# A change to a kernel

A Trainium2 kernel in raw Bass. Each change is traced through the code before it is run; then its result is given, and at the end why.

## The inputs

From the reference program:

~~~python
D_MODEL = 1024
BATCH = 1
SEQ = 512
DEPTH = 2
HEAD_DIM = 64
D_MIX = D_MODEL
DIFF_WIDTH = D_MIX // 2
DIFF_HEADS = DIFF_WIDTH // (2 * HEAD_DIM)
SWA_WIDTH = D_MIX - DIFF_WIDTH
SWA_HEADS = SWA_WIDTH // HEAD_DIM
SWA_KV_HEADS = 2
SWA_GROUP = SWA_HEADS // SWA_KV_HEADS
WINDOW = 128
BLOCK = 128
ROPE_THETA = 10000.0
D_FF = -(-8 * D_MODEL // (3 * 256)) * 256
EPS = 1e-6
NEG = -1e30
DQ_DIFF = DIFF_HEADS * 2 * HEAD_DIM
DK_DIFF = DIFF_HEADS * 2 * HEAD_DIM
DV_DIFF = DIFF_HEADS * 2 * HEAD_DIM
DQ_SWA = SWA_HEADS * HEAD_DIM
DK_SWA = SWA_KV_HEADS * HEAD_DIM
DV_SWA = SWA_KV_HEADS * HEAD_DIM
SPLITS = tuple(np.cumsum([DQ_DIFF, DK_DIFF, DV_DIFF, DQ_SWA, DK_SWA])[:].tolist())
D_IN_PROJ = DQ_DIFF + DK_DIFF + DV_DIFF + DQ_SWA + DK_SWA + DV_SWA
kernel_name = "hymba_diffattn_swa_sink_sandwich_adaln"
_drawn_inputs = setup_inputs
def setup_inputs(seed: int = 0) -> dict:
    key = jax.random.key(seed)
    ks = jax.random.split(key, 20)
    f32 = jnp.float32
    nrm = lambda k, shape, s: jax.random.normal(k, shape, f32) * s
    gain = lambda k, shape: 1.0 + 0.02 * jax.random.normal(k, shape, f32)
    return {
        "x": nrm(ks[0], (BATCH, SEQ, D_MODEL), 1.0),
        "c": nrm(ks[1], (BATCH, D_MODEL), 1.0),
        "ada_w": nrm(ks[2], (DEPTH, D_MODEL, 6 * D_MODEL), 0.5 * D_MODEL ** -0.5),
        "ada_b": nrm(ks[3], (DEPTH, 6 * D_MODEL), 0.02),
        "g_mix_pre": gain(ks[4], (DEPTH, D_MODEL)),
        "g_mix_post": gain(ks[5], (DEPTH, D_MODEL)),
        "g_ffn_pre": gain(ks[6], (DEPTH, D_MODEL)),
        "g_ffn_post": gain(ks[7], (DEPTH, D_MODEL)),
        "w_in": nrm(ks[8], (DEPTH, D_MODEL, D_IN_PROJ), D_MODEL ** -0.5),
        "lambda_q1": nrm(ks[9], (DEPTH, HEAD_DIM), 0.1),
        "lambda_k1": nrm(ks[10], (DEPTH, HEAD_DIM), 0.1),
        "lambda_q2": nrm(ks[11], (DEPTH, HEAD_DIM), 0.1),
        "lambda_k2": nrm(ks[12], (DEPTH, HEAD_DIM), 0.1),
        "subln_g": gain(ks[13], (DEPTH, 2 * HEAD_DIM)),
        "sinks": nrm(ks[14], (DEPTH, SWA_HEADS), 0.5),
        "w_out": nrm(ks[15], (DEPTH, D_MIX, D_MODEL), D_MIX ** -0.5),
        "w_gate": nrm(ks[16], (DEPTH, D_MODEL, D_FF), D_MODEL ** -0.5),
        "w_up": nrm(ks[17], (DEPTH, D_MODEL, D_FF), D_MODEL ** -0.5),
        "w_down": nrm(ks[18], (DEPTH, D_FF, D_MODEL), D_FF ** -0.5),
    }
def setup_inputs(seed=0):
    import zlib
    import numpy as np
    out = dict(_drawn_inputs(seed))
    spreads = {}
    factors = {'g_mix_pre': 6.206,
     'g_mix_post': 5.997,
     'g_ffn_pre': 5.162,
     'g_ffn_post': 6.918,
     'lambda_q1': 8.0,
     'lambda_k1': 3.756,
     'lambda_q2': 3.335,
     'lambda_k2': 2.902,
     'subln_g': 6.787,
     'sinks': 8.0}
    for name, (base, spread) in spreads.items():
        noise = np.random.default_rng([zlib.crc32(name.encode()), seed]).standard_normal(out[name].shape)
        drawn = base * np.exp(spread * noise) if base else spread * noise
        out[name] = __import__('jax').numpy.asarray(drawn.astype(out[name].dtype))
    for name, factor in factors.items():
        out[name] = (out[name] * factor).astype(out[name].dtype)
    return out
~~~

## The kernel

This version passes the check below. Parts that the changes do not touch are left out, as marked.

~~~python
from contextlib import ExitStack
import math
import concourse.bass as bass
from concourse import mybir
F32 = mybir.dt.float32
F32R = mybir.dt.float32r
BF16 = mybir.dt.bfloat16
ALU = mybir.AluOpType
ACT = mybir.ActivationFunctionType
AX_X = mybir.AxisListType.X
P = 128
NEG = -1e30
# ... lines 13 to 20 left out
STEPS = mixer_steps()
N_STEPS = len(STEPS)
N_DIFF = sum(kind == "diff" for kind, _, _ in STEPS)
N_SWA = N_STEPS - N_DIFF
def transition(post, pre, after, head=True, late_sum=False):
    tl = []
    for n in range(6):
        if post and n < 4:
            tl.append(("square_y", n, 0))
        if pre and 0 <= n - 1 < 4 and (head or n - 1 >= 2):
            tl.append(("square_x", n - 1, 0))
        if post and n < 4:
            tl.append(("update", n, 0))
        if late_sum and n == 0:
            tl.append(("late_sum", 4, 0))
        if pre and 0 <= n - 1 < 4 and (head or n - 1 >= 2):
            tl += [("norm", n - 1, 0), ("turn_x", n - 1, 0)]
        if pre and 0 <= n - 2 < 4:
            tl.append(("h", n - 2, 0))
            tl += after[n - 2]
    return tl
def into_mixer(post):
    def group(t):
        return [("group", 0, t), ("group_end", 0, t)]
# ... lines 45 to 59 stand in the diff
        out = []
        if is_step(n - 2):
            out.append(("probs", n - 2, 0))
# ... lines 63 to 86 left out
    def group(u, t, middle, end):
        if sums and u < 9:
            end = end + [("ada_sum", sums.pop(), 0)]
# ... lines 90 to 95 left out
        if t < ada_units.count(u):
            item = next(ada)
            tl.append(item)
            if item[0] == "ada_end" and item[2] == 3:
                sums.append(item[1])
# ... lines 101 to 108 left out
        before = {3: 1, 5: 2}.get(u)
# ... lines 110 to 126 left out
    while n < N_STEPS + 4:
        tl.extend(front(n) + back(n, LATE))
        n += 1
# ... lines 130 to 136 stand in the diff
                 w_gate, w_up, w_down, rope, out):
    _, SEQ, D = x.shape
    DEPTH = w_in.shape[0]
    F = w_gate.shape[2]
    T = SEQ // P
    K = D // P
    FB = F // P
# ... lines 144 to 148 left out
    U_FFN = 13
    U_DOWN = U_FFN + 2 * PAIRS
    UNITS = U_DOWN + PAIRS
    assert T == 4 and K == 8 and SH == 8 and UNITS % 2 == 0 and PAIRS == 11
    LAM_INIT = [0.8 - 0.6 * math.exp(-0.3 * layer) for layer in range(DEPTH)]
    GAINS = 2 * K + 1
    SMALL = 16 * (3 * DEPTH + 6)
    PROLOGUE = ([("square_x", 0, 0), ("norm", 0, 0), ("turn_x", 0, 0),
                 ("square_x", 1, 0), ("norm", 1, 0), ("turn_x", 1, 0)]
# ... lines 158 to 167 stand in the diff
            if kind == "group_end" and a == 12 and b == 3:
                behind = True
            elif behind and kind == "square_y":
                stage = 1
            yield kind, a, b, stage
    with ExitStack() as ctx:
        def sb(name, shape, dt=F32):
            return ctx.enter_context(nc.sbuf_tensor(name, shape, dt))
        def sem(name):
            return ctx.enter_context(nc.semaphore(name))
        x_sb = sb("x_sb", [P, T, D])
        hT_hi = sb("hT_hi", [P, K, SEQ], F32R)
        hT_lo = sb("hT_lo", [P, K, SEQ], F32R)
# ... lines 181 to 186 left out
        ada_raw = sb("ada_raw", [P, K, 256])
        ada_bias = sb("ada_bias", [P, 256])
        ada_acc = sb("ada_acc", [P, 1024])
        gg = sb("gg", [P, 2, D])
# ... lines 191 to 200 left out
        c_sb = sb("c_sb", [P, 3, K])
        gain_rows = sb("gain_rows", [DEPTH * GAINS, P])
        gain = sb("gain", [P, DEPTH, GAINS])
        mod = sb("mod", [P, DEPTH, 4, K])
# ... lines 205 to 224 left out
        silu = scr[:, 0, :].rearrange("p (f n) -> p f n", f=2)
        lam_v = probsT[:, :].rearrange("p (q l n) -> p q l n", q=4, l=DEPTH)
        first_bias = scr[:, :, :].rearrange("p s n -> p (s n)")
        ps = ctx.enter_context(nc.psum_tensor("ps", [P, 8, 512], F32))
        BS, BT, BO = 4, 6, 7
# ... lines 230 to 236 left out
        gg_in = [sem(f"gg_in{s}") for s in range(2)]
# ... lines 238 to 249 left out
        x_updated = sem("x_updated")
# ... lines 251 to 260 left out
        turn_free = sem("turn_free")
# ... lines 262 to 272 left out
        oT_hi_ready = sem("oT_hi_ready")
        ada_done = sem("ada_done")
        late_summed = sem("late_summed")
# ... lines 276 to 282 stand in the diff
        g_lo_done = sem("g_lo_done")
        out_done = sem("out_done")
        turn_use = {"gains": 1}
        for layer in range(DEPTH):
            for kind, a, b in timeline(layer):
                if kind in ("turn_qk", "turn_o", "probs"):
                    turn_use[layer, kind, a, b] = len(turn_use) + 1
# ... lines 290 to 300 stand in the diff
            n = u // 2 + 1 + sum(v % 2 == u % 2 and v <= u for v in (3, 4, 7, 8))
            return 16 * ((UNITS // 2 + 2) * layer + n)
        CHUNK_OF = {0: 0, 2: 1, 4: 2, 6: 3, 8: 4}
        BARE = (1, 3, 5, 7, 9, 10, 11)
        def wait_unit_end(eng, layer, u):
# ... lines 306 to 315 left out
            elif u < U_DOWN:
                done = FB * layer + 2 * ((u - U_FFN) // 2) + 2
                eng.wait_ge(up_ready if (u - U_FFN) % 2 else gate_ready, done)
# ... lines 319 to 324 left out
        def into(layer, stage):
            return 4 * (2 * layer + stage)
        ROTATIONS = [(layer, chunk, t) for layer in range(DEPTH) for chunk in (0, 1, 2, 4) for t in range(T)]
# ... lines 328 to 331 left out
        def step_keys(n):
            kind, i, _ = STEPS[n]
# ... lines 334 to 336 left out
        def mixer_parts(layer, u):
            if u == 0:
                return [(rows(w_in[layer], 0, K)[:, :, 2048:2304], 0, K, 256)]
# ... lines 340 to 358 left out
        def _(sp):
            def slot_free(layer, u):
                g = UNITS * layer + u
                if g >= 2:
                    sp.wait_ge(lo_done, 2 * (g - 1))
            def load_unit(layer, u):
                slot_free(layer, u)
                for src, at, blocks, cols in mixer_parts(layer, u):
                    dst = slot(w_raw, u)[:, at:at + blocks * cols].rearrange("p (k n) -> p k n", n=cols)
                    sp.dma_start(dst, src).then_inc(unit_in[u % 2], 16)
            def load_ada(layer, col, done):
                sp.wait_ge(ada_done, done)
# ... lines 371 to 376 stand in the diff
            for b in range(8):
                if b >= 5:
                    sp.wait_ge(ada_done, b - 4)
                dst = wide[:, (b % 5) * UNIT:(b % 5 + 1) * UNIT].rearrange("p (k n) -> p k n", k=K)
                sp.dma_start(dst, ada_w[0].rearrange("(p k) n -> p k n", k=K)[:, :, 256 * b:256 * (b + 1)])\
                    .then_inc(ada_in[b % 5], 16)
                if b == 0:
                    sp.wait_ge(consts, 1)
                    sp.dma_start(first_bias[0:1, :], ada_b[0:1, 0:2048]).then_inc(first_bias_in, 16)
                    for layer in range(DEPTH):
                        r = GAINS * layer
                        sp.dma_start(gain_rows[r:r + K, :], g_mix_pre[layer].rearrange("(k p) -> k p", p=P)).then_inc(small_in, 16)
                        sp.dma_start(gain_rows[r + K:r + 2 * K, :], g_ffn_pre[layer].rearrange("(k p) -> k p", p=P))\
                            .then_inc(small_in, 16)
                        sp.dma_start(gain_rows[r + 2 * K:r + GAINS, :], subln_g[layer:layer + 1, :]).then_inc(small_in, 16)
                    for q, v in enumerate((lambda_q1, lambda_q2, lambda_k1, lambda_k2)):
                        sp.dma_start(lam_v[:, q], v.partition_broadcast(P)).then_inc(small_in, 16)
                    sp.dma_start(sink[:, 0, :], sinks.rearrange("l h -> (l h)").partition_broadcast(P)).then_inc(small_in, 16)
                    sp.dma_start(rope_sb[:, :, :], rope.rearrange("(t p) n -> p t n", p=P)).then_inc(small_in, 16)
                if b == 4:
                    for t in range(2, T):
                        sp.dma_start(x_sb[:, t, :], x[0, t * P:(t + 1) * P, :]).then_inc(x_in[t], 16)
                    load_unit(0, 0)
            load_unit(0, 1)
            for layer in range(DEPTH):
                load_unit(layer, 2)
                for kind, a, b in MIXER[layer]:
                    if kind == "split" and b == 0 and a + 1 < U_FFN:
                        load_unit(layer, a + 1)
# ... lines 406 to 415 stand in the diff
                    sp.dma_start(dst, rows(w[layer], 0, K)[:, :, bass.ds(p * 256, 256)]).then_inc(unit_in[u % 2], 16)
                g0 = UNITS * layer + U_FFN
                load_gate_up(w_gate, U_FFN, 0, 2 * (g0 - 1))
                for p0, pairs, ahead, j, blocks in FFN_PAIRS:
                    with sp.Fori(0, pairs) as i:
                        load_gate_up(w_up, U_FFN + 1, i + p0, i * 4 + 2 * (g0 + 2 * p0))
                        load_gate_up(w_gate, U_FFN, i + (p0 + 1), i * 4 + 2 * (g0 + 2 * p0 + 1))
                        if layer + ahead < DEPTH:
# ... lines 424 to 429 stand in the diff
                    dst = slot(w_raw, u).rearrange("p (k n) -> p k n", k=2)
                    sp.dma_start(dst, w_down[layer, bass.ds(d * 256, 256), :].rearrange("(k p) n -> p k n", p=P))\
                        .then_inc(unit_in[u % 2], 16)
                g0 = UNITS * layer + U_DOWN
                load_down(U_DOWN, 0, 2 * (g0 - 1))
                with sp.Fori(0, 4) as i:
# ... lines 436 to 442 stand in the diff
                    load_unit(layer + 1, 0)
                    load_unit(layer + 1, 1)
            for t in range(T):
                sp.wait_ge(x_updated, 8 * DEPTH - 4 + t + 1)
                sp.dma_start(out[0, t * P:(t + 1) * P, :], x_sb[:, t, :]).then_inc(out_done, 16)
            sp.wait_ge(out_done, 16 * T)
        @block.gpsimd
        def _(pool):
            chain = [0]
            def link(ins):
                chain[0] += 1
                ins.then_inc(pool_chain, 1)
                pool.wait_ge(pool_chain, chain[0])
            pool.memset(first_bias, 0.0).then_inc(consts, 1)
            pool.memset(ada_bias[:, :], 0.0).then_inc(consts, 1)
            link(pool.memset(ident[:, :], 0.0))
# ... lines 459 to 461 left out
            link(pool.memset(pw[:, :], -0.5))
            link(pool.memset(ident_b[:, :], 0.0))
            pool.affine_select(out=ident_b[:, :], in_=ident_b[:, :], compare_op=ALU.not_equal, fill=1.0, base=0,
                               pattern=[[-1, P]], channel_multiplier=1).then_inc(consts, 1)
            link(pool.memset(mask[:, :, :], 0.0))
# ... lines 467 to 470 left out
            def inverse_root(out_ap, in_ap, op, operand, n):
                link(pool.tensor_scalar(in_ap, in_ap, operand, EPS, op, ALU.add))
                return pool.tensor_tensor(out_ap, in_ap, pw[:, 0:n], ALU.pow)
            def item(layer, kind, a, b, stage):
                if kind == "square_y":
                    pool.wait_ge(y_squared, into(layer, stage) - 4 + a + 1)
                    inverse_root(rstd[:, a, 0:1], ssq[:, a, 0:1], ALU.add, ssq[:, a, 1:2], 1).then_inc(y_rstd, 1)
                if kind == "square_x":
                    pool.wait_ge(x_squared, into(layer, stage) + a + 1)
                    inverse_root(rstd[:, a, 1:2], ssq[:, a, 2:3], ALU.mult, 1.0, 1).then_inc(x_rstd, 1)
                if kind == "finish_diff":
                    pool.wait_ge(od_squared, 8 * layer + 4 * b + a + 1)
                    link(inverse_root(dsq[:, 1, :], dsq[:, 0, :], ALU.mult, 1.0 / P, 2))
                    pool.tensor_tensor(dsq[:, 2, :], dsq[:, 1, :], zinv[:, a % 2, 2 * b:2 * b + 2], ALU.mult)\
                        .then_inc(od_scale, 1)
# ... lines 486 to 491 left out
        def _(act):
# ... lines 493 to 500 left out
            def item(layer, kind, a, b, stage):
                if kind == "split":
                    split_hi(layer, a, b)
                if kind == "square_y":
                    n = into(layer, stage) + a
                    act.wait_ge(y_ready, n - 3)
                    if a >= 2:
                        if layer < DEPTH:
                            act.wait_ge(xT_ready, n - 1)
                        else:
                            act.wait_ge(x_updated, n - 5)
                    for half in range(2):
                        ins = act.activation(work[:, a % 2, 512 * half:512 * (half + 1)], ps[:, a + 4 * half, :],
                                             ACT.Square, scale=D ** -0.5, accum_out=ssq[:, a, half:half + 1])
                    ins.then_inc(y_squared, 1)
                if kind == "square_x":
                    n = into(layer, stage) + a
# ... lines 518 to 521 left out
                    else:
                        act.wait_ge(x_updated, n - 3)
                    act.activation(work[:, a % 2, :], x_sb[:, a, :], ACT.Square, scale=D ** -0.5,
                                   accum_out=ssq[:, a, 2:3]).then_inc(x_squared, 1)
                if kind == "h":
                    n = into(layer, stage) + a + 1
# ... lines 528 to 537 stand in the diff
                                             bias=mod[:, layer, 2 * stage, k:k + 1],
                                             scale=mod[:, layer, 2 * stage + 1, k:k + 1])
                    ins.then_inc(h_ready, 1)
                if kind == "evac" and a in (0, 3):
# ... lines 542 to 546 left out
                if kind == "turn_qk":
                    act.wait_ge(turned, turn_use[layer, kind, a, b])
                    tok = slice(b * P, (b + 1) * P)
                    src = ps[:, BT, :].rearrange("p (j n) -> p j n", j=4)
                    if a == 0:
                        act.activation(ksT[:, tok], src[:, 0], ACT.Copy).then_inc(turn_free, 1)
                    elif a == 1:
                        act.activation(qsT[:, :, tok], src, ACT.Copy).then_inc(turn_free, 1)
                    else:
                        h0 = 0 if a == 2 else 2
                        act.activation(qdT[:, h0:h0 + 2, tok], src[:, 0:2], ACT.Copy)
                        act.activation(kdT[:, h0:h0 + 2, tok], src[:, 2:4], ACT.Copy).then_inc(turn_free, 1)
                if kind == "scores":
                    what, i, h = STEPS[a]
                    act.wait_ge(max_ready, step_count(layer, a))
                    if a >= 2:
                        act.wait_ge(turned, turn_use[layer, "probs", a - 2, 0])
                    for m in range(2):
# ... lines 565 to 568 left out
                        ins = act.activation(scr[:, a % 2, 512 * m:512 * m + step_keys(a)], ps[:, BS + m, 0:step_keys(a)],
                                             ACT.Exp, bias=bias, scale=SCALE, accum_out=total)
                    ins.then_inc(exp_ready, 1)
                if kind == "probs":
                    act.wait_ge(turned, turn_use[layer, kind, a, b])
# ... lines 574 to 576 left out
                    act.activation(probsT[:, 0:width], ps[:, BT, 0:width], ACT.Copy).then_inc(turn_free, 1)
                if kind == "sinks":
                    act.wait_ge(sink_sum, 4 * layer + a + 1)
                    act.activation(zinv[:, a % 2, :], zinv[:, a % 2, :], ACT.Exp).then_inc(sink_exp, 1)
                if kind == "finish_diff":
# ... lines 582 to 585 left out
                    for h in range(2):
                        head = 2 * b + h
                        ins = act.activation(squares[:, h, :], ps[:, BO, head * P:(head + 1) * P], ACT.Square,
                                             scale=zinv[:, a % 2, head:head + 1], accum_out=dsq[:, 0, h:h + 1])
                    ins.then_inc(od_squared, 1)
                if kind == "turn_o":
                    act.wait_ge(turned, turn_use[layer, kind, a, b])
                    tok = slice(a * P, (a + 1) * P)
                    src = ps[:, BT, :].rearrange("p (j n) -> p j n", j=4)
                    if b:
                        act.activation(hT_hi[:, 0:4, tok], src, ACT.Copy, scale=gain[:, layer, 2 * K:GAINS])\
# ... lines 597 to 600 left out
            act.activation(c_sb[:, 1, :], c_sb[:, 0, :], ACT.Exp, scale=-1.0).then_inc(c_exp, 1)
            for layer in range(DEPTH):
                for n_item, (kind, a, b, stage) in enumerate(stages(timeline(layer))):
                    item(layer, kind, a, b, stage)
# ... lines 605 to 618 stand in the diff
                    act.wait_ge(up_ready, i * 2 + (done + 2 * p0))
# ... lines 620 to 626 stand in the diff
                    half_hi(1, 1)
                for p0, pairs, _, _, _ in FFN_PAIRS:
                    skip = int(p0 == 0)
                    with act.Fori(0, pairs - skip) as i:
                        pair_hi(i, p0 + skip)
                def down_hi(i, d):
                    for half in range(2):
                        half_hi(U_DOWN + d, half)
                    s = 2 * (d % 2)
                    act.activation(gT_hi[:, s:s + 2, :], wide[:, bass.ds(i * 1024 + d * 1024, 1024)]
# ... lines 637 to 643 stand in the diff
                wait_unit_end(act, layer, U_DOWN - 1)
                act.wait_ge(unit_in[(U_DOWN + 1) % 2], loads_landed(layer, U_DOWN + 1))
                down_hi(0, 1)
# ... lines 647 to 654 left out
                if layer + 1 < DEPTH:
                    split_hi(layer + 1, 0, 0)
                    split_hi(layer + 1, 0, 1)
            for kind, a, b in transition(True, False, None):
                item(DEPTH, kind, a, b, 0)
        @block.tensor
        def _(pe):
# ... lines 662 to 665 left out
            def take_bank(use):
                if use > 1:
                    pe.wait_ge(turn_free, use - 1)
            def sum_columns(bank):
                for k in range(K):
# ... lines 671 to 673 left out
            def ada_sum(layer, j):
                pe.wait_ge(ada_done, ada_count(layer, j, 3))
# ... lines 676 to 680 left out
                else:
                    take_bank(turn_use[layer, j, 0])
                    sum_columns(BT).then_inc(turned, 1)
            def group(layer, u, t, half):
# ... lines 685 to 687 left out
                if u == 0:
                    pe.wait_ge(h_split, into(layer, 0) + t + 1)
# ... lines 690 to 695 left out
                elif u <= 8:
                    first = u % 2 == 1
# ... lines 698 to 711 left out
                elif u <= 10:
                    bank = t + 4 * (u - 9)
                    if half == 0 and u == 9:
                        pe.wait_ge(rotated, rotation(layer, 4, t) + 1)
                        if t == 0:
                            pe.wait_ge(turn_free, turn_use[layer, "turn_o", 3, 0])
                    elif half == 0 and t == 0:
                        pe.wait_ge(exp_ready, step_count(layer, N_STEPS - 1))
                    elif half == 0 and t == 2:
                        pe.wait_ge(turn_free, turn_use[layer, "turn_o", 3, 1])
# ... lines 722 to 728 left out
                else:
                    if half == 0 and t == 0 and u == 11:
                        pe.wait_ge(turn_free, turn_use[layer, "turn_o", 3, 1])
# ... lines 732 to 740 left out
            def block_product(bank, u, f, tok, ready):
                for k in range(K):
                    at = slice(256 * k + P * f, 256 * k + P * (f + 1))
                    ins = product(ps[:, bank, tok], slot(w_hi, u)[:, at], slot(w_lo, u)[:, at],
                                  hT_hi[:, k, tok], hT_lo[:, k, tok], k == 0, k == K - 1)
                if ready is not None:
                    ins.then_inc(ready, 1)
            def item(layer, kind, a, b, stage):
                if kind == "late_sum":
                    pe.wait_ge(ada_done, ada_count(layer, a, 3))
# ... lines 751 to 758 stand in the diff
                                           work[:, a % 2, k * P:(k + 1) * P], ident[:, :])
                    ins.then_inc(xT_ready, 1)
                if kind == "ada_sum":
# ... lines 762 to 764 left out
                if kind == "gate_half":
                    if a == 0:
                        pe.wait_ge(lo_done, 2 * (UNITS * layer + U_FFN + 1))
                    pe.wait_ge(h_split, into(layer, 1) + 2 * (a + 1))
# ... lines 769 to 771 left out
                if kind == "turn_qk":
                    take_bank(turn_use[layer, kind, a, b])
# ... lines 774 to 776 left out
                    for j, s in enumerate(src):
                        ins = pe.transpose(ps[:, BT, j * P:(j + 1) * P], s, ident[:, :])
                    ins.then_inc(turned, 1)
                if kind == "scores":
                    what, i, h = STEPS[a]
                    chunk = 1 if what == "swa" else 2 if h < 2 else 4
                    pe.wait_ge(turn_free, turn_use[layer, "turn_qk", chunk, i])
# ... lines 784 to 800 left out
                if kind == "probs":
# ... lines 802 to 807 left out
                    blocks = step_keys(a) // P
# ... lines 809 to 814 left out
                if kind == "values":
                    what, i, h = STEPS[a]
                    pe.wait_ge(turn_free, turn_use[layer, "probs", a, 0])
                    blocks = step_keys(a) // P
# ... lines 819 to 854 left out
            pe.transpose(ps[:, BT, 0:n_rows], gain_rows[:, :], ident[0:n_rows, 0:n_rows]).then_inc(turned, 1)
            for layer in range(DEPTH):
                for kind, a, b, stage in stages(timeline(layer)):
                    item(layer, kind, a, b, stage)
                done = FB * layer
                g0 = UNITS * layer + U_FFN
                def up_unit(i, p0, free):
                    pe.wait_ge(lo_done, i * 4 + 2 * (g0 + 2 * p0 + 2))
                    for f in range(2):
                        if free:
                            pe.wait_ge(gated, i * 2 + (done + 2 * p0 - 1 + f))
                        block_product(2 + f, U_FFN + 1, f, slice(0, SEQ), up_ready)
                def pair(i, p0):
                    pe.wait_ge(lo_done, i * 4 + 2 * (g0 + 2 * p0 + 1))
                    for f in range(2):
                        pe.wait_ge(gate_free, i * 2 + (done + 2 * p0 - 1 + f))
                        block_product(f, U_FFN, f, slice(0, SEQ), gate_ready)
                    up_unit(i, p0, True)
                up_unit(0, 0, False)
                for p0, pairs, ahead, j, _ in FFN_PAIRS:
                    skip = int(p0 == 0)
                    with pe.Fori(0, pairs - skip) as i:
                        pair(i, p0 + skip)
                    if layer + ahead < DEPTH:
                        ada_sum(layer + ahead, j)
                pair(0, 10)
                g0 = UNITS * layer + U_DOWN
                def down_unit(i, d, by_tile=False):
# ... lines 883 to 888 left out
                    for k, half, t in order:
                        if d == 0 and k == 0 and half == 0:
                            pe.wait_ge(gated, done + FB)
# ... lines 892 to 894 left out
                                      rhs512(w_hi, u, 2 * k + half), rhs512(w_lo, u, 2 * k + half),
                                      d == 0 and k == 0, d == PAIRS - 1 and k == 1)
                        if by_tile and (k, half) == (1, 0):
# ... lines 898 to 904 stand in the diff
                    down_unit(i * 2, 1)
                    down_unit(i * 2, 2)
                down_unit(0, 9)
                down_unit(0, 10, by_tile=True)
        @block.vector
        def _(dve):
            chain = [0]
            def link(ins, i=None):
                chain[0] += 1
                ins.then_inc(dve_chain, 1)
                dve.wait_ge(dve_chain, chain[0] if i is None else i + chain[0])
# ... lines 916 to 922 left out
            def ada_block(raw, bias, acc, i=None, rows=range(K)):
                for k in rows:
                    ins = dve.scalar_tensor_tensor(out=acc, in0=raw[:, k, :], scalar=c_sb[:, 2, k:k + 1],
                                                   in1=bias if k == 0 else acc, op0=ALU.mult, op1=ALU.add)
                    if k < K - 1:
                        link(ins, i)
                if rows[-1] == K - 1:
                    ins.then_inc(ada_done, 1)
            def scale_out(layer, stage, bank):
                return dve.scalar_tensor_tensor(out=mod[:, layer, 2 * stage + 1, :], in0=ps[:, bank, 0:K], scalar=1.0,
                                                in1=gain[:, layer, stage * K:(stage + 1) * K], op0=ALU.add, op1=ALU.mult)
            def ada_out(layer, j):
                s = 2 * (j // 3)
                if j in (2, 5):
                    dve.wait_ge(gg_in[j // 3], 16 * (layer + 1))
                    for half in range(2):
                        col = slice(512 * half, 512 * (half + 1))
                        dve.wait_ge(turned, turn_use[layer, j, half])
                        dve.tensor_tensor(gg[:, j // 3, col], ps[:, BT, :], gg[:, j // 3, col], ALU.mult)\
                            .then_inc(turn_free, 1)
                    return
                dve.wait_ge(turned, turn_use[layer, j, 0])
# ... lines 945 to 951 stand in the diff
                if kind in ("ada", "ada_end"):
                    if layer == 0 and a < 2:
                        n = 4 * a + b
                        if kind == "ada":
# ... lines 956 to 958 left out
                        raw = wide[:, (n % 5) * UNIT:(n % 5 + 1) * UNIT].rearrange("p (k n) -> p k n", k=K)
                        bias = first_bias[:, 256 * n:256 * (n + 1)]
                    else:
                        if kind == "ada":
                            dve.wait_ge(ada_block_in, 32 * (ada_count(layer, a, b) - 8))
                        raw, bias = ada_raw[:, :, :], ada_bias[:, :]
                    ada_block(raw, bias, ada_acc[:, 256 * b:256 * (b + 1)], rows=range(4) if kind == "ada" else range(4, K))
                if kind == "ada_sum":
                    ada_out(layer, a)
                if kind == "late_sum":
                    dve.wait_ge(late_summed, layer + 1)
                    scale_out(layer, 1, BS).then_inc(late_mod_ready, 1)
                if kind == "update":
                    gate = 1 - stage
                    dve.wait_ge(y_rstd, into(layer, stage) - 4 + a + 1)
                    w = work[:, a % 2, :]
                    for half in range(2):
                        col = slice(512 * half, 512 * (half + 1))
                        ins = dve.scalar_tensor_tensor(out=w[:, col], in0=ps[:, a + 4 * half, :], scalar=rstd[:, a, 0:1],
                                                       in1=gg[:, gate, col], op0=ALU.mult, op1=ALU.mult)
                    link(ins)
                    dve.tensor_tensor(x_sb[:, a, :], x_sb[:, a, :], w, ALU.add).then_inc(x_updated, 1)
                if kind == "norm":
                    dve.wait_ge(x_rstd, into(layer, stage) + a + 1)
                    dve.tensor_scalar(work[:, a % 2, :], x_sb[:, a, :], rstd[:, a, 1:2], None, ALU.mult)\
                        .then_inc(xn_ready, 1)
                if kind == "h":
                    dve.wait_ge(h_ready, into(layer, stage) + a + 1)
# ... lines 987 to 991 left out
                if kind == "evac" and a != 3:
# ... lines 993 to 997 left out
                    if r >= 2:
                        dve.wait_ge(turned, turn_use[ROTATIONS[r - 2][0], "turn_qk", ROTATIONS[r - 2][1], ROTATIONS[r - 2][2]])
# ... lines 1000 to 1016 left out
                    dve.tensor_tensor(to, own, crossed, ALU.add).then_inc(rotated, 1)
# ... lines 1018 to 1029 left out
                if kind == "combine":
                    _, i, h = STEPS[a]
# ... lines 1032 to 1038 left out
                    dve.scalar_tensor_tensor(out=scr[:, a % 2, 0:keys], in0=scr[:, a % 2, 512:512 + keys],
                                             scalar=d[:, 6:7], in1=scr[:, a % 2, 0:keys],
                                             op0=ALU.mult, op1=ALU.add).then_inc(diff_ready, 1)
# ... lines 1042 to 1049 left out
                if kind == "finish_swa":
                    s = a % 2
                    dve.wait_ge(values_ready, step_count(layer, 4 * a + 3))
                    if a >= 2:
                        dve.wait_ge(turned, turn_use[layer, "turn_o", a - 2, 0])
# ... lines 1055 to 1058 left out
                if kind == "scale_diff":
                    dve.wait_ge(od_scale, 8 * layer + 4 * b + a + 1)
                    col = slice(2 * b * P, 2 * (b + 1) * P)
                    dve.tensor_tensor(od[:, a, col].rearrange("p (h n) -> p h n", h=2),
                                      ps[:, BO, col].rearrange("p (h n) -> p h n", h=2),
                                      dsq[:, 2, :].unsqueeze(2).broadcast_to([P, 2, P]), ALU.mult)\
                        .then_inc(od_ready, 1)
                if kind == "turn_o":
                    dve.wait_ge(oT_hi_ready, 8 * layer + 4 * b + a + 1)
                    tok = slice(a * P, (a + 1) * P)
                    src = ps[:, BT, :].rearrange("p (j n) -> p j n", j=4)
                    if b:
                        dve.scalar_tensor_tensor(out=hT_lo[:, 0:4, tok], in0=src, scalar=gain[:, layer, 2 * K:GAINS],
                                                 in1=hT_hi[:, 0:4, tok].bitcast(F32), op0=ALU.mult, op1=ALU.subtract)\
                            .then_inc(turn_free, 1)
                    else:
                        dve.tensor_tensor(gT_lo[:, :, tok], src, gT_hi[:, :, tok].bitcast(F32), ALU.subtract)\
                            .then_inc(turn_free, 1)
            dve.wait_ge(c_exp, 1)
            link(dve.tensor_scalar(c_sb[:, 1, :], c_sb[:, 1, :], 1.0, None, ALU.add))
            link(dve.reciprocal(c_sb[:, 2, :], c_sb[:, 1, :]))
            link(dve.tensor_tensor(c_sb[:, 2, :], c_sb[:, 2, :], c_sb[:, 0, :], ALU.mult))
            dve.wait_ge(small_in, SMALL)
            link(dve.tensor_tensor(lam_v[:, 0:2], lam_v[:, 0:2], lam_v[:, 2:4], ALU.mult))
            dve.reduce_sum(lam[:, 0, :], lam_v[:, 0:2].rearrange("p q l n -> p (q l) n"), AX_X).then_inc(lam_sums, 1)
            dve.tensor_scalar(sink[:, 1, :], sink[:, 0, :], -1.0, None, ALU.mult)
            dve.wait_ge(turned, turn_use["gains"])
            link(dve.tensor_copy(gain[:, :, :].rearrange("p l n -> p (l n)"), ps[:, BT, 0:DEPTH * GAINS]))
            for layer in range(DEPTH):
                g = gain[:, layer, 2 * K:GAINS]
                ins = dve.tensor_scalar(g, g, 1.0 - LAM_INIT[layer], None, ALU.mult)
            ins.then_inc(turn_free, 1)
            for layer in range(DEPTH):
                for n_item, (kind, a, b, stage) in enumerate(stages(timeline(layer))):
                    item(layer, kind, a, b, stage)
                    if layer == 0 and n_item == len(PROLOGUE) - 1:
                        dve.wait_ge(lam_exp, 1)
                        for m in range(DEPTH):
                            link(dve.scalar_tensor_tensor(out=neg_lam[:, m:m + 1], in0=lam[:, 1, DEPTH + m:DEPTH + m + 1],
# ... lines 1098 to 1109 stand in the diff
                    dve.tensor_tensor(wide[:, bass.ds((i + p) * 2 * SEQ + f * SEQ, SEQ)], silu[:, f, :],
                                      ps[:, 2 + f, :], ALU.mult).then_inc(gated, 1)
                silu_gate(0, 0, done + 1)
# ... lines 1113 to 1128 stand in the diff
                    for half in range(2):
# ... lines 1130 to 1136 stand in the diff
                    for e in range(blocks):
                        loop_ada(i, of, j, b0 + e, blocks, li)
                    for f in range(2):
                        multiply(f, i, p0, done + 2 * p0 + 1, done + 2 * p0 + 1)
                    assert chain[0] - start == per
                    return per
                for p0, pairs, ahead, j, blocks in FFN_PAIRS:
# ... lines 1144 to 1150 stand in the diff
                def down_lo(i, d):
                    u = UNITS * layer + U_DOWN + d
                    for half in range(2):
# ... lines 1154 to 1162 left out
                silu_gate(0, 0, done + 21)
                silu_gate(1, 0, done + 21)
                down_lo(0, 0)
                multiply(0, 0, 10, done + 21, done + 21)
                multiply(1, 0, 10, done + 21, done + 21)
                down_lo(0, 1)
# ... lines 1169 to 1175 stand in the diff
                down_lo(0, 10)
                if layer + 1 < DEPTH:
                    split_lo(layer + 1, 0, 0)
                    split_lo(layer + 1, 0, 1)
            for kind, a, b in transition(True, False, None):
                item(DEPTH, kind, a, b, 0)
# ... lines 1182 to 1187 left out
_INS = ["x", "c", "ada_w", "ada_b", "g_mix_pre", "g_mix_post", "g_ffn_pre", "g_ffn_post", "w_in",
# ... lines 1189 to 1210 left out
~~~

## The check

Each version is built for the chip and then run in the instruction-level simulator with its race detector on. The run must end, and the outputs must be finite and agree with the reference within bounds. A version can fail by a data race, a semaphore race, a deadlock, NaN or inf, wrong values, a read of memory that it has not written, or a refusal by the build. The simulator fills memory that was never written with NaN and refuses most reads of bytes that still belong to an earlier tile.

## Change 1, to the kernel above

~~~diff
--- before.py
+++ after.py
@@ -45,15 +45,15 @@
     after = [group(0) + [("evac", 0, 0)], group(1) + [("evac", 0, 1)], group(2) + [("split", 1, 0)],
              group(3) + [("split", 1, 1), ("turn_qk", 0, 0), ("evac", 0, 2), ("turn_qk", 0, 1), ("evac", 0, 3)]]
     return transition(post, True, after, head=post)
-def into_ffn():
+def into_ffn(first):
     after = [[], [("gate_half", 0, 0)], [("split", 14, 0)], [("gate_half", 1, 0), ("split", 14, 1)]]
-    return transition(True, True, after, late_sum=True)
+    return transition(True, True, after, late_sum=first)
 def mixer(first):
     tl = []
     ada_units = (1, 1, 1, 1, 3, 3, 3, 3, 5, 5, 5, 5, 6, 6, 6, 6, 10, 10, 10, 11, 11, 11, 12, 12)
-    ada_units = ada_units if first else ada_units[8:]
-    ada = iter([(kind, j, b) for j in range(2 if first else 3, 5) for b in range(4) for kind in ("ada", "ada_end")])
-    sums = [] if first else [2]
+    ada_units = ada_units if first else ()
+    ada = iter([(kind, j, b) for j in range(2, 5) for b in range(4) for kind in ("ada", "ada_end")] if first else ())
+    sums = [] if first else [4]
     def is_step(n, kinds=("swa", "diff")):
         return 0 <= n < N_STEPS and STEPS[n][0] in kinds
     def front(n):
@@ -130,7 +130,7 @@
     for u in range(10, 13):
         for t in range(4):
             group(u, t, [], [])
-    assert next(ada, None) is None and sums == [4]
+    assert next(ada, None) is None and sums == [4] * first
     return tl
 def hymba_kernel(nc, x, c, ada_w, ada_b, g_mix_pre, g_mix_post, g_ffn_pre, g_ffn_post, w_in,
                  lambda_q1, lambda_k1, lambda_q2, lambda_k2, subln_g, sinks, w_out,
@@ -158,10 +158,10 @@
                 + [(kind, 0, b) for b in range(4) for kind in ("ada", "ada_end")] + [("ada_sum", 0, 0), ("split", 0, 0)]
                 + [(kind, 1, b) for b in range(4) for kind in ("ada", "ada_end")] + [("split", 0, 1), ("ada_sum", 1, 0)])
     MIXER = [mixer(layer == 0) for layer in range(DEPTH)]
-    INTO_FFN = into_ffn()
-    FFN_PAIRS = [(0, 4, 0, 5, 1), (4, 4, 1, 0, 1), (8, 2, 1, 1, 2)]
+    INTO_FFN = [into_ffn(layer == 0) for layer in range(DEPTH)]
+    FFN_PAIRS = [(0, 2, 0, 5, 2), (2, 2, 1, 0, 2), (4, 2, 1, 1, 2), (6, 2, 1, 2, 2), (8, 2, 1, 3, 2)]
     def timeline(layer):
-        return (PROLOGUE if layer == 0 else []) + into_mixer(layer > 0) + MIXER[layer] + INTO_FFN
+        return (PROLOGUE if layer == 0 else []) + into_mixer(layer > 0) + MIXER[layer] + INTO_FFN[layer]
     def stages(items):
         stage, behind = 0, False
         for kind, a, b in items:
@@ -276,7 +276,7 @@
         late_mod_ready = sem("late_mod_ready")
         gate_ready = sem("gate_ready")
         up_ready = sem("up_ready")
-        gate_exp = sem("gate_exp")
+        gate_sigmoid = sem("gate_sigmoid")
         gate_free = sem("gate_free")
         gated = sem("gated")
         g_hi_done = sem("g_hi_done")
@@ -290,11 +290,10 @@
                 if kind == "ada_sum":
                     for half in range(2 if a == 2 else 1):
                         turn_use[layer, a, half] = len(turn_use) + 1
-            for half in range(2):
-                turn_use[layer, 5, half] = len(turn_use) + 1
-            if layer + 1 < DEPTH:
-                for j in range(2):
-                    turn_use[layer + 1, j, 0] = len(turn_use) + 1
+            for _, _, ahead, j, _ in FFN_PAIRS:
+                if layer + ahead < DEPTH:
+                    for half in range(2 if j in (2, 5) else 1):
+                        turn_use[layer + ahead, j, half] = len(turn_use) + 1
         def ada_count(layer, j, b):
             return 24 * layer + 4 * j + b + 1
         def loads_landed(layer, u):
@@ -371,6 +370,10 @@
                 sp.dma_start(ada_raw[:, :, :], ada_w[layer].rearrange("(p k) n -> p k n", k=K)[:, :, bass.ds(col, 256)])\
                     .then_inc(ada_block_in, 16)
                 sp.dma_start(ada_bias[0:1, :], ada_b[layer:layer + 1, bass.ds(col, 256)]).then_inc(ada_block_in, 16)
+            def load_post_gain(layer, s):
+                if layer:
+                    sp.wait_ge(x_updated, into(layer, 0) - 4 * (1 - s))
+                sp.dma_start(gg[:, s, :], (g_mix_post, g_ffn_post)[s][layer].partition_broadcast(P)).then_inc(gg_in[s], 16)
             sp.dma_start(c_sb[:, 0, :], c.rearrange("a (p k) -> (a p) k", k=K)).then_inc(c_in, 16)
             for t in range(2):
                 sp.dma_start(x_sb[:, t, :], x[0, t * P:(t + 1) * P, :]).then_inc(x_in[t], 16)
@@ -406,10 +409,9 @@
                     if kind == "ada":
                         load_ada(layer, 1024 * a + 256 * b, ada_count(layer, a, b) - 1)
                     if kind == "group" and (a, b) == (1, 1):
-                        for s, g in enumerate((g_mix_post, g_ffn_post)):
-                            if layer:
-                                sp.wait_ge(x_updated, into(layer, 0))
-                            sp.dma_start(gg[:, s, :], g[layer].partition_broadcast(P)).then_inc(gg_in[s], 16)
+                        if layer == 0:
+                            load_post_gain(0, 0)
+                        load_post_gain(layer, 1)
                 def load_gate_up(w, u, p, done):
                     sp.wait_ge(lo_done, done)
                     dst = slot(w_raw, u).rearrange("p (k n) -> p k n", k=K)
@@ -424,6 +426,8 @@
                             for e in range(blocks):
                                 load_ada(layer + ahead, i * (256 * blocks) + (1024 * j + 256 * e),
                                          i * blocks + (ada_count(layer + ahead, j, e) - 1))
+                    if p0 == 0 and layer + 1 < DEPTH:
+                        load_post_gain(layer + 1, 0)
                 load_gate_up(w_up, U_FFN + 1, 10, 2 * (g0 + 20))
                 def load_down(u, d, done):
                     sp.wait_ge(lo_done, done)
@@ -436,7 +440,7 @@
                     load_down(U_DOWN + 1, i * 2 + 1, i * 4 + 2 * g0)
                     load_down(U_DOWN, i * 2 + 2, i * 4 + 2 * (g0 + 1))
                     if layer + 1 < DEPTH:
-                        load_ada(layer + 1, i * 256 + 1024 * 2, i + (ada_count(layer + 1, 2, 0) - 1))
+                        load_ada(layer + 1, i * 256 + 1024 * 4, i + (ada_count(layer + 1, 4, 0) - 1))
                 load_down(U_DOWN + 1, 9, 2 * (g0 + 8))
                 load_down(U_DOWN, 10, 2 * (g0 + 9))
                 if layer + 1 < DEPTH:
@@ -528,10 +532,10 @@
                     act.wait_ge(xT_ready, n)
                     if n > 2:
                         act.wait_ge(h_split, n - 2)
-                    if a == 0 and stage:
-                        act.wait_ge(late_mod_ready, layer + 1)
+                    if a == 0 and stage and layer == 0:
+                        act.wait_ge(late_mod_ready, 1)
                     elif a == 0:
-                        act.wait_ge(turn_free, turn_use[layer, 1, 0])
+                        act.wait_ge(turn_free, turn_use[layer, 4 if stage else 1, 0])
                     for k in range(K):
                         ins = act.activation(scr[:, a % 2, k * P:(k + 1) * P],
                                              ps[:, a + 4 * (k // 4), (k % 4) * P:(k % 4 + 1) * P], ACT.Identity,
@@ -605,14 +609,14 @@
                     if layer == 0 and n_item == len(PROLOGUE) - 1:
                         act.wait_ge(lam_sums, 1)
                         act.activation(lam[:, 1, :], lam[:, 0, :], ACT.Exp).then_inc(lam_exp, 1)
-                def exps(i, ready, free):
+                def sigmoids(i, ready, free):
                     for f in range(2):
                         act.wait_ge(gate_ready, i + (ready + f))
                         if free is not None:
                             act.wait_ge(gated, i + (free + f))
-                        act.activation(silu[:, f, :], ps[:, f, :], ACT.Exp, scale=-1.0).then_inc(gate_exp, 1)
+                        act.activation(silu[:, f, :], ps[:, f, :], ACT.Sigmoid).then_inc(gate_sigmoid, 1)
                 done = FB * layer
-                exps(0, done + 1, None)
+                sigmoids(0, done + 1, None)
                 split_hi(layer, U_FFN + 2, 0)
                 split_hi(layer, U_FFN + 2, 1)
                 def pair_hi(i, p0):
@@ -620,7 +624,7 @@
                     act.wait_ge(unit_in[0], i * 16 + loads_landed(layer, U_FFN + 2 * p0 + 1))
                     half_hi(0, 0)
                     half_hi(0, 1)
-                    exps(i * 2, done + 2 * p0 + 1, done + 2 * p0 - 1)
+                    sigmoids(i * 2, done + 2 * p0 + 1, done + 2 * p0 - 1)
                     act.wait_ge(gate_ready, i * 2 + (done + 2 * p0 + 2))
                     act.wait_ge(unit_in[1], i * 16 + loads_landed(layer, U_FFN + 2 * p0 + 2))
                     half_hi(1, 0)
@@ -637,7 +641,7 @@
                                    .rearrange("p (k n) -> p k n", k=2), ACT.Copy).then_inc(g_hi_done, 1)
                 split_hi(layer, U_DOWN - 1, 0)
                 split_hi(layer, U_DOWN - 1, 1)
-                exps(0, done + 21, done + 19)
+                sigmoids(0, done + 21, done + 19)
                 act.wait_ge(gate_ready, done + 22)
                 act.wait_ge(unit_in[U_DOWN % 2], loads_landed(layer, U_DOWN))
                 down_hi(0, 0)
@@ -751,8 +755,8 @@
                     pe.wait_ge(x_updated, into(layer, 1) - 4 + 1)
                     sum_columns(BS).then_inc(late_summed, 1)
                 if kind == "turn_x":
-                    if a == 0 and stage:
-                        pe.wait_ge(late_mod_ready, layer + 1)
+                    if a == 0 and stage and layer == 0:
+                        pe.wait_ge(late_mod_ready, 1)
                     pe.wait_ge(xn_ready, into(layer, stage) + a + 1)
                     for k in range(K):
                         ins = pe.transpose(ps[:, a + 4 * (k // 4), (k % 4) * P:(k % 4 + 1) * P],
@@ -898,7 +902,7 @@
                             ins.then_inc(y_ready, 1)
                     if not by_tile:
                         ins.then_inc(unit_done, 1)
-                last_sum = turn_use[layer + 1, 1, 0] if layer + 1 < DEPTH else turn_use[layer, 5, 1]
+                last_sum = turn_use[layer + 1, 3, 0] if layer + 1 < DEPTH else turn_use[layer, 5, 1]
                 pe.wait_ge(turn_free, last_sum)
                 down_unit(0, 0)
                 with pe.Fori(0, 4) as i:
@@ -945,7 +949,7 @@
                 if j in (0, 3):
                     dve.tensor_copy(mod[:, layer, s, :], ps[:, BT, 0:K]).then_inc(turn_free, 1)
                 else:
-                    scale_out(layer, 0, BT).then_inc(turn_free, 1)
+                    scale_out(layer, j // 3, BT).then_inc(turn_free, 1)
             def item(layer, kind, a, b, stage):
                 if kind == "split":
                     split_lo(layer, a, b)
@@ -1098,12 +1102,9 @@
                                                           scalar=-LAM_INIT[m], in1=lam[:, 1, m:m + 1],
                                                           op0=ALU.add, op1=ALU.subtract))
                 done = FB * layer
-                def silu_gate(f, i, exp_count, li=None):
-                    s = silu[:, f, :]
-                    dve.wait_ge(gate_exp, i + (exp_count + f))
-                    link(dve.tensor_scalar(s, s, 1.0, None, ALU.add), li)
-                    link(dve.reciprocal(s, s), li)
-                    dve.tensor_tensor(s, ps[:, f, :], s, ALU.mult).then_inc(gate_free, 1)
+                def silu_gate(f, i, count):
+                    dve.wait_ge(gate_sigmoid, i + (count + f))
+                    dve.tensor_tensor(silu[:, f, :], ps[:, f, :], silu[:, f, :], ALU.mult).then_inc(gate_free, 1)
                 def multiply(f, i, p, up_count, free_count):
                     dve.wait_ge(gate_free, i * 2 + (free_count + f))
                     dve.wait_ge(up_ready, i * 2 + (up_count + f))
@@ -1113,16 +1114,17 @@
                 silu_gate(1, 0, done + 1)
                 split_lo(layer, U_FFN + 2, 0)
                 split_lo(layer, U_FFN + 2, 1)
-                item(layer, "ada", 5, 0, 1)
-                item(layer, "ada_end", 5, 0, 1)
+                blocks = FFN_PAIRS[0][4]
+                for b in range(blocks):
+                    item(layer, "ada", 5, b, 1)
+                    item(layer, "ada_end", 5, b, 1)
                 multiply(0, 0, 0, done + 1, done + 1)
                 multiply(1, 0, 0, done + 1, done + 1)
-                PER_PAIR = 4
                 def loop_ada(i, of, j, b, blocks, li):
                     dve.wait_ge(ada_block_in, i * (32 * blocks) + 32 * (ada_count(of, j, b) - 8))
                     ada_block(ada_raw[:, :, :], ada_bias[:, :], ada_acc[:, bass.ds(i * (256 * blocks) + 256 * b, 256)], li)
                 def pair_lo(i, p0, of, j, blocks, b0):
-                    per = PER_PAIR + (K - 1) * blocks
+                    per = (K - 1) * blocks
                     li = i * per
                     start = chain[0]
                     hi = 2 * (UNITS * layer + U_FFN + 2 * p0 + 1)
@@ -1130,7 +1132,7 @@
                         dve.wait_ge(hi_done, i * 4 + (hi + half + 1))
                         half_lo(0, half)
                     for f in range(2):
-                        silu_gate(f, i * 2, done + 2 * p0 + 1, li)
+                        silu_gate(f, i * 2, done + 2 * p0 + 1)
                     for half in range(2):
                         dve.wait_ge(hi_done, i * 4 + (hi + 2 + half + 1))
                         half_lo(1, half)
@@ -1144,7 +1146,7 @@
                     skip = int(p0 == 0)
                     with_ada = layer + ahead < DEPTH
                     with dve.Fori(0, pairs - skip) as i:
-                        per = pair_lo(i, p0 + skip, layer + ahead, j, blocks if with_ada else 0, skip)
+                        per = pair_lo(i, p0 + skip, layer + ahead, j, blocks if with_ada else 0, skip * blocks)
                     chain[0] += (pairs - skip - 1) * per
                     if with_ada:
                         ada_out(layer + ahead, j)
@@ -1169,7 +1171,7 @@
                 with dve.Fori(0, 4) as i:
                     down_lo(i * 2, 2)
                     if layer + 1 < DEPTH:
-                        loop_ada(i, layer + 1, 2, 0, 1, i * (K - 1))
+                        loop_ada(i, layer + 1, 4, 0, 1, i * (K - 1))
                     down_lo(i * 2, 3)
                 if layer + 1 < DEPTH:
                     chain[0] += 3 * (K - 1)
~~~

### Trace

1. Inventory, in the diff's order.
- `into_ffn(first)`: `late_sum` items only in layer 0.
- `mixer`: layer 1 has no ada items, and `sums` starts as `[4]`. The closing assertion becomes `sums == [4] * first`.
- `FFN_PAIRS`: five groups of two pairs with two blocks each, for (layer 0, j=5) and (layer 1, j=0..3). `INTO_FFN` becomes a list.
- Semaphore `gate_exp` becomes `gate_sigmoid`.
- `turn_use` numbering follows `FFN_PAIRS`.
- SP: `load_post_gain`, with gg[0] of layer 1 loaded during layer 0's FFN. The down loop loads j=4.
- ACT: the `h` wait, and Sigmoid in place of Exp.
- PE: the `turn_x` wait and `last_sum`.
- DVE: `scale_out(layer, j // 3, BT)`, a one-instruction `silu_gate`, a two-block prologue, `per`, `b0`, and j=4 in the down loop.

2. Build-time lists. In layer 1, `iter(())` is empty and `ada_units.count(u)` is 0, so `next(ada)` is never called. The first `group` with u < 9 pops 4, leaving `[]`, equal to `[4] * False`. In layer 0, j=4 ends at u=12, so `[4]` remains. The assertion holds both times.

3. `ada_done` order. `ada_count` is `24*layer + 4*j + b + 1`. The executed order is layer 0 j=0..5 (1 to 24), layer 1 j=0..3 in the FFN pairs (25 to 40), j=4 in the down loop (41 to 44), and j=5 in layer 1's FFN (45 to 48). The down load's base wait is `ada_count(1,4,0)-1` = 40, and layer 1's j=5 load waits 44. Numbers and order agree.

4. Block indices in the pair loops. For p0=0, SP runs i=0,1 with columns `i*512 + 5120 + 256*e`. DVE does blocks 0 and 1 in the prologue, then one trip with `b0 = skip * blocks` = 2, giving blocks 2 and 3 and accumulator columns 512 and 768. The wait is `32*(ada_count(0,5,2)-8)` = 32*15 = 480, where block 2 is the 15th load after the first eight. For p0=2, b0=0: i=0 gives columns 0 and 256, i=1 gives 512 and 768. For p0=8 the last trip has the same form. All 1024 columns are covered once.

5. Does the single `ada_raw` buffer deadlock with two blocks per pair? SP in trip p issues up(p), gate(p+1), block e=0, then waits for e=0's `ada_done` before e=1. DVE in pair p splits up(p) and gate(p+1), does both blocks, then multiplies. Everything DVE needs before block e=0 was already issued by SP in that trip. PE's pair(p) needs lo halves that come before the blocks, and `gate_free` comes from `silu_gate`, also before them. ACT's `gated` wait concerns pair p-1. In the prologue, SP's gate(1) precedes the blocks and DVE's `split_lo(layer, U_FFN + 2, …)` precedes them too. No cycle.

6. `ada_acc` reuse. After each pair group that has ada blocks DVE runs `ada_out`, which waits `turned` for that sum, for both halves when j is 2 or 5. Only then does it start the next j. Layer 0's j=4 is read by `late_sum`, and DVE waits `late_summed` before j=5. Layer 1's j=4 stays in `ada_acc` from the down loop until the mixer's `ada_sum`. No layer 1 mixer item writes it, and DVE's `ada_out(1,4)` precedes j=5. Each overwrite is therefore behind the PE read.

7. Bank BT numbering. Layer 0's FFN assigns (0,5,0), (0,5,1), (1,0,0), (1,1,0), (1,2,0), (1,2,1), (1,3,0), which is PE's order of `ada_sum(layer + ahead, j)`. Layer 1's timeline then adds only (1,4,0) for ada, so no key repeats and `len(turn_use) + 1` is consistent. The down projection, which takes every bank, waits `turn_use[layer + 1, 3, 0]`, the last of them. The body of `ada_sum` for its other branch is left out; its DVE side already treats 2 and 5 alike, with two halves.

8. `gg`. With `into(1,0)` = 8, `load_post_gain(1, 0)` waits `x_updated` >= 4. Layer 0's into-FFN updates, stage 1 with `gate = 1 - stage` = 0, are counts 1 to 4, so all gg[0] reads are done. `load_post_gain(1, 1)` waits 8, the four updates that read gg[1]. `ada_out(1, 2)` waits `gg_in[0]` >= 32. SP issues that load after the p0=0 loop and before the p0=2 loop, so DVE, which needs it only after p0=6, cannot block it. `ada_out(0,5)` waits `gg_in[1]` >= 16, posted in layer 0's mixer. Does the write wait for old readers and the new reader for the write? Yes, through those three lines.

9. `mod` in layer 1. j=0 and j=1 fill slots 0 and 1; j=3 writes s=2; j=4 writes `2*stage+1` = 3 from bank BT. ACT's `h` at stage 1 waits `turn_free` >= `turn_use[1,4,0]`, which DVE's `scale_out` posts, and slot 2 came earlier on DVE. The j // 3 for j=1 is still 0.

10. The removed `late_mod_ready` wait before `turn_x` in layer 1. It kept PE off bank 4 (`BS`) while DVE read the late sum. Layer 1 has no late sum. Bank 4's other reader there is `update` a=0, and `xn_ready` follows that update on DVE through `x_updated`'s instruction and `norm`. Closed by `pe.wait_ge(xn_ready, …)`.

11. Sigmoid. ACT computes sigmoid(gate) from PSUM into `silu`, and DVE multiplies by PSUM: gate times sigmoid, as before. DVE has one PSUM input (`ps[:, f, :]`), the other in SBUF, which is legal. ACT posts `gate_sigmoid` on completion and DVE waits `count + f`. In pair p the wait is `i*2 + done + 2p + 1 + f`, matching one increment per f. ACT's overwrite waits `gated`; PE's next bank write waits `gate_free`. The read in `multiply` follows `gate_free`, so the same-engine read-after-write is covered, as the Trainium skill's Vector page requires. The Trainium skill's Scalar page lists Sigmoid among the functions, with a 40 ULP budget.

12. DVE chain. `silu_gate` no longer links, so a pair contributes 7 links per block: `per` = 14. The wait is `i*14 + chain[0]`; after two trips `chain[0]` gains another 14, and for p0=0 gains 0. In layer 1, for p0 >= 2, blocks=0 and `per`=0: no link uses `li`, and the assertion reads 0 == 0. The prologue's links are ordinary.

13. Weighing. No fault was found. The riskiest new accesses are the early gg[0] load, closed by `x_updated` >= 4 and `gg_in[0]` >= 32, and the long-lived j=4 sums, closed by `ada_count(1,4,3)` = 44 and DVE order. What is left is the unprinted sum branch and loops of a single trip. The forecast is a pass.

Verdict before the run: it passes the check (chance of passing: 85 in 100).

### Result

The version passed the check.

## Why change 1 passed

A near version read memory that it had not written, or went out of bounds:

~~~text
RuntimeError: Attempt to read data for sbuf tensor mod (id: 32) accessed memory that's uninitialized
~~~

From that version to this one:

~~~diff
--- before.py
+++ after.py
@@ -903,5 +903,5 @@
                     if not by_tile:
                         ins.then_inc(unit_done, 1)
-                last_sum = turn_use[layer + 1, 1, 0] if layer + 1 < DEPTH else turn_use[layer, 5, 1]
+                last_sum = turn_use[layer + 1, 3, 0] if layer + 1 < DEPTH else turn_use[layer, 5, 1]
                 pe.wait_ge(turn_free, last_sum)
                 down_unit(0, 0)
@@ -950,5 +950,5 @@
                     dve.tensor_copy(mod[:, layer, s, :], ps[:, BT, 0:K]).then_inc(turn_free, 1)
                 else:
-                    scale_out(layer, 0, BT).then_inc(turn_free, 1)
+                    scale_out(layer, j // 3, BT).then_inc(turn_free, 1)
             def item(layer, kind, a, b, stage):
                 if kind == "split":
~~~

The change moves layer 1's `j == 4` scale from `late_sum` to the mixer's `ada_sum`. The easiest place to break is the slot that `ada_out` fills. `scale_out(layer, stage, bank)` writes `mod[:, layer, 2 * stage + 1, :]`. With `scale_out(layer, j // 3, BT)`, `j` of 1 gives slot 1 and `j` of 4 gives slot 3, with the FFN gain columns.

In layer 1, ACT's stage 1 `h` reads `mod[:, layer, 2 * stage + 1, k:k + 1]`, slot 3, after `turn_free` reaches `turn_use[layer, 4 if stage else 1, 0]`.

The near version kept `scale_out(layer, 0, BT)`. Its `j` of 4 rewrote layer 1's slot 1, the semaphore still counted, and slot 3 of layer 1 had no writer. The message names tensor `mod` and uninitialized memory; the reader is likely that ACT `h`. The old kernel passed the literal 0 safely, because `j` of 4 went through `scale_out(layer, 1, BS)` in both layers.

The deciding rule, no read of unwritten bytes, comes from the message; the slot arithmetic comes from the code. The near version's other difference, `last_sum` on `turn_use[layer + 1, 1, 0]`, no longer names the last sum's read of bank `BT`; PE's `lo_done` wait in `up_unit` of `pair(0, 10)`, whose last count DVE posts after `ada_out(1, 3)`, likely holds the down projection behind that read all the same. It leaves no `mod` slot unwritten, so it does not explain this message; its effect alone is not run.

On a chip. No chip run of this version is shown, and a pass in the simulator leaves that open.

The trace in hindsight. The forecast was right. Step 9 decided it: `j == 4` fills slot 3 before `h` reads it. Step 7 also closed the `last_sum` line.

Step 10 is false in "Bank 4's other reader there is `update` a=0". ACT's `square_y` with `a` of 0 reads `ps[:, a + 4 * half, :]`, which is bank 4 for `half` of 1. It is ordered too: `y_squared`, then `y_rstd`, then `update`. Step 11's `i*2 + done + 2p + 1 + f` holds only with `p` read as the argument `p0`; for pair number `p` the wait is `done + 2p + 1 + f`.

The other numbers recount: `ada_done` 40 and 44, the 480 wait, `x_updated` 4 and 8, `per` 14. Step 7 rested in part on the left-out branch of `ada_sum`; the pass settles that doubt for the simulator.

To carry over. When a sum moves from its own path into a shared helper, check that the helper's slot, formerly a literal, follows the new caller's index, since the semaphore counts even when the wrong slot is written. Check also that the wait before bank reuse names the new last sum.
